# A change to a kernel

A Trainium2 kernel in Tile. Each change is traced through the code before it is run; then its result is given, and at the end why.

## The inputs

From the reference program:

~~~python
D_MODEL = 1024
BATCH = 1
SEQ = 256
DEPTH = 2
DEC_BATCH = 1
DEC_SEQ = 1024
PAST_LEN = 256
GRID_W = 64
N_MIXERS = 2
N_GLA = (DEPTH + 1) // 2
N_ATT = DEPTH // 2
GLA_HEADS = 4
GLA_DK = D_MODEL // 2 // GLA_HEADS
GLA_DV = D_MODEL // GLA_HEADS
GLA_RANK = 16
GLA_TAU = 16.0
GLA_CHUNK = 64
GLA_QD = GLA_HEADS * GLA_DK
GLA_VD = GLA_HEADS * GLA_DV
GLA_IN = 2 * GLA_QD + 2 * GLA_VD
HEAD_DIM = 128
ATT_HEADS = D_MODEL // HEAD_DIM
ATT_KV_HEADS = ATT_HEADS // 4
ATT_QD = ATT_HEADS * HEAD_DIM
ATT_KD = ATT_KV_HEADS * HEAD_DIM
ATT_IN = 2 * ATT_QD + 2 * ATT_KD
Q_BLOCK = 128
ROPE_THETA = 10000.0
EPS = 1e-6
kernel_name = "hybrid_gla_gqa_diffusion_step"
_drawn_inputs = setup_inputs
def setup_inputs(seed: int = 0) -> dict:
    key = jax.random.key(seed)
    ks = jax.random.split(key, 24)
    f32 = jnp.float32
    nrm = lambda k, shape, s: jax.random.normal(k, shape, f32) * s
    return {
        "x_prompt": nrm(ks[0], (BATCH, SEQ, D_MODEL), 1.0),
        "x_sample": nrm(ks[1], (DEC_BATCH, DEC_SEQ, D_MODEL), 1.0),
        "state_gla": nrm(ks[2], (DEC_BATCH, N_GLA, 2, GLA_HEADS, GLA_DK, GLA_DV), 1.0),
        "cache_k": nrm(ks[3], (DEC_BATCH, N_ATT, PAST_LEN, ATT_KV_HEADS, HEAD_DIM), 1.0),
        "cache_v": nrm(ks[4], (DEC_BATCH, N_ATT, PAST_LEN, ATT_KV_HEADS, HEAD_DIM), 1.0),
        "c": nrm(ks[5], (DEC_BATCH, D_MODEL), 1.0),
        "c_ctx": nrm(ks[6], (D_MODEL,), 1.0),
        "norm_g": 1.0 + nrm(ks[7], (DEPTH, D_MODEL), 0.1),
        "w_ada": nrm(ks[8], (DEPTH, D_MODEL, 3 * D_MODEL), 0.5 * D_MODEL ** -0.5),
        "b_ada": nrm(ks[9], (DEPTH, 3 * D_MODEL), 0.02),
        "gla_w_in": nrm(ks[10], (N_GLA, D_MODEL, GLA_IN), D_MODEL ** -0.5),
        "gla_wa1": nrm(ks[11], (N_GLA, 2, D_MODEL, GLA_RANK), D_MODEL ** -0.5),
        "gla_wa2": nrm(ks[12], (N_GLA, 2, GLA_RANK, GLA_QD), GLA_RANK ** -0.5),
        "gla_ba": nrm(ks[13], (N_GLA, 2, GLA_QD), 0.1),
        "gla_onorm": 1.0 + nrm(ks[14], (N_GLA, GLA_DV), 0.1),
        "gla_w_out": nrm(ks[15], (N_GLA, GLA_VD, D_MODEL), GLA_VD ** -0.5),
        "att_w_in": nrm(ks[16], (N_ATT, D_MODEL, ATT_IN), D_MODEL ** -0.5),
        "att_qnorm": 1.0 + nrm(ks[17], (N_ATT, HEAD_DIM), 0.1),
        "att_knorm": 1.0 + nrm(ks[18], (N_ATT, HEAD_DIM), 0.1),
        "att_w_out": nrm(ks[19], (N_ATT, ATT_QD, D_MODEL), ATT_QD ** -0.5),
    }
def setup_inputs(seed=0):
    import zlib
    import numpy as np
    out = dict(_drawn_inputs(seed))
    spreads = {}
    factors = {'state_gla': 8.0, 'cache_k': 8.0, 'cache_v': 8.0, 'gla_onorm': 2.789, 'att_qnorm': 8.0}
    for name, (base, spread) in spreads.items():
        noise = np.random.default_rng([zlib.crc32(name.encode()), seed]).standard_normal(out[name].shape)
        drawn = base * np.exp(spread * noise) if base else spread * noise
        out[name] = __import__('jax').numpy.asarray(drawn.astype(out[name].dtype))
    for name, factor in factors.items():
        out[name] = (out[name] * factor).astype(out[name].dtype)
    return out
~~~

## The kernel

This version passes the check below. Parts that the changes do not touch are left out, as marked.

~~~python
from contextlib import ExitStack, contextmanager
import concourse.bass as bass
import concourse.tile as tile
from concourse import mybir
from concourse._compat import with_exitstack
F16 = mybir.dt.float16
BF16 = mybir.dt.bfloat16
F32 = mybir.dt.float32
I32 = mybir.dt.int32
AF = mybir.ActivationFunctionType
ALU = mybir.AluOpType
AX = mybir.AxisListType
PSUM = bass.MemoryType.PSUM
DRAM = bass.MemoryType.DRAM
P = 128
D = 1024
KT = D // P
TP, TS = 256, 1024
T = TP + TS
NT = T // P
NTP = TP // P
PAST = 256
GH, DK, DV, RANK = 4, 128, 256, 16
# ... lines 24 to 36 left out
OUT = (1, 0, 2, 3, 4)
# ... lines 38 to 60 left out
class K:
    def __init__(self, ctx, tc, I, O, dbg=None):
        self.ctx, self.tc, self.nc, self.I, self.O, self.dbg = ctx, tc, tc.nc, I, O, dbg or {}
        self.n, self.held = 0, {}
        self.ahead = {}
    def pool(self, name, bufs=1, space=None, ctx=None, side=None):
# ... lines 67 to 72 left out
    def t(self, pool, shape, dt, tag, bufs=None):
        self.n += 1
        kw = {} if bufs is None else {"bufs": bufs}
        return pool.tile(shape, dt, tag=tag, name=f"{tag}_{self.n}", **kw)
    def bank(self, tag, bufs=None):
        if tag in self.held:
            return self.held.pop(tag)
        return self.t(self.ps, [P, 512], F32, tag, 2 if tag == "mm" else bufs)
    @contextmanager
    def later(self, name):
        n = LATER.get(name, 0)
        self.tc.cur_priority += n
        yield
        self.tc.cur_priority -= n
    def pow2(self, mx, n=1, cross=True):
        nc, sp = self.nc, self.small
        if cross:
            ps = self.bank(self.p2_bank)
            up = mx.bitcast(BF16)
            one = self.ident.bitcast(BF16)[:, 1 : 2 * P : 2]
# ... lines 93 to 97 left out
            m = self.t(sp, [P, n], F32, "p2m")
            nc.vector.tensor_reduce(m, ps[:, 0 : n * P].rearrange("p (n k) -> p n k", n=n), AX.X, ALU.max)
        else:
            m = mx
        m2 = self.t(sp, [P, n], F32, "p2c")
        nc.vector.tensor_scalar_max(m2, m, 1e-30)
        e = self.t(sp, [P, n], I32, "p2e")
        nc.vector.tensor_scalar(e, m2.bitcast(I32), 0x7F800000, None, ALU.bitwise_and)
        s = self.t(sp, [P, n], I32, "p2s")
        nc.vector.tensor_scalar(s, e, -1, C268, ALU.mult, ALU.add)
# ... lines 108 to 115 stand in the diff
            self.nc.vector.tensor_scalar(o, a, b, const, ALU.mult, ALU.mult)
        return o
    def rstd(self, ssq, n, tag):
        nc = self.nc
        w = ssq.shape[1]
        a = self.t(self.sm, [P, w], F32, tag + "a")
        nc.vector.tensor_scalar(a, ssq, 1.0 / n, EPS, ALU.mult, ALU.add)
        r = self.t(self.sm, [P, w], F32, tag)
# ... lines 124 to 131 left out
    def hT(self, k, a, n):
# ... lines 133 to 142 left out
    def scale(self, st):
        nc = self.nc
        mx = self.t(self.small, [P, 4], F32, "wmx")
# ... lines 146 to 152 left out
    def fill_out(self, w, st):
        nc = self.nc
        mx = self.t(self.small, [P, 2, 2], F32, "wmx")
        par = st.rearrange("p (q b j) n -> p q b j n", q=2, j=2)
        for q in range(2):
            for b in range(2):
                nc.vector.tensor_reduce(
                    mx[:, q, b : b + 1], par[:, q, :, b, :], AX.XY, ALU.max, apply_absolute_value=True
                )
        o2 = self.onorm.unsqueeze(1).to_broadcast([P, 2, 2])
        nc.vector.tensor_tensor(mx, mx, o2, ALU.mult)
# ... lines 164 to 170 stand in the diff
                hi, lo = (t.rearrange("p (q b j) n -> p q b j n", q=2, j=2)[:, q, :, b, :] for t in w[0:2])
                nc.scalar.activation(hi, par[:, q, :, b, :], AF.Copy, scale=so[:, b : b + 1])
                nc.vector.scalar_tensor_tensor(lo, par[:, q, :, b, :], so[:, b : b + 1], hi, ALU.mult, ALU.subtract)
# ... lines 174 to 185 left out
        s, inv = self.scale(st)
# ... lines 187 to 201 left out
    def wload(self, name, place, later=None):
        d, inv = self.ahead.pop(name)
# ... lines 204 to 211 left out
    def logsig(self, x, n, tag="ls"):
        nc = self.nc
        u = self.t(self.ew, [P, n], F32, tag)
        nc.scalar.activation(u, x, AF.Abs)
        nc.scalar.activation(u, u, AF.Exp, scale=-1.0)
        nc.scalar.activation(u, u, AF.Ln, bias=1.0)
        nc.vector.scalar_tensor_tensor(u, x, 0.0, u, ALU.min, ALU.subtract)
        return u
    def silu(self, x, n, tag="ls"):
        nc = self.nc
# ... lines 222 to 243 stand in the diff
        for k, r in enumerate(rows):
# ... lines 245 to 249 left out
        m = self.t(self.p1, [P, 512], F32, "mod")
        nc.scalar.copy(m[:, 0:256], ps[:, 0:256])
        nc.vector.tensor_copy(m[:, 256:512], ps[:, 256:512])
        ps = self.bank("cs")
# ... lines 254 to 262 stand in the diff
        return l, b, to
    def gemv(self, l, b, to):
        nc = self.nc
        ps = self.bank("mm")
        for k in range(KT):
            j = k % 4
            nc.tensor.matmul(
                ps[32 * j : 32 * j + 32, 0:256], self.cst[:, k, :], to[:, k, :],
                start=k < 4, stop=k >= 4, tile_position=(0, 32 * j), skip_group_check=True,
# ... lines 272 to 321 stand in the diff
        for j in range(2):
            self.nc.sync.dma_start(self.gbr[j], self.gb_d[j, i : i + 1, :].to_broadcast([P, D]))
    def mod_tile(self, i, x, parts, after=None):
        nc = self.nc
        hi, lo = parts
        ssq = self.t(self.sm, [P, 1], F32, "nt_s")
        nc.scalar.activation(hi, x, AF.Square, accum_out=ssq)
        r = self.rstd(ssq, D, "nt_r")
        g, b = self.gbr
        with ExitStack() as c:
            if after is not None:
                c.enter_context(self.tc.issue_after(after))
            nc.vector.scalar_tensor_tensor(x, x, r, g, ALU.mult, ALU.mult)
            cuts = [slice(512 * j, 512 * j + 512) for j in range(2)]
            for a in cuts:
                nc.vector.tensor_tensor(x[:, a], x[:, a], b[:, a], ALU.add)
            for a in cuts:
                nc.scalar.copy(hi[:, a], x[:, a])
                nc.vector.tensor_tensor(lo[:, a], x[:, a], hi[:, a], ALU.subtract)
        for t, p in ((self.hT_hi, hi), (self.hT_lo, lo)):
            nc.sync.dma_start_transpose(t[:, :, i * P : i * P + P], p)
# ... lines 343 to 349 stand in the diff
        for j, x in enumerate(xs):
            last = nc.vector.tensor_scalar(x, x, r[:, j : j + 1], None, ALU.mult)
        return last.ins
    def transpose(self, xs, k, tag):
        ps = self.bank(tag)
        for j, x in enumerate(xs):
            self.nc.tensor.transpose(ps[:, j * P : j * P + P], x[:, k * P : k * P + P], self.ident)
        return ps[:, 0 : len(xs) * P]
    def modulate(self, xT, k, t0, act=False, h=None):
# ... lines 359 to 365 left out
        last = nc.scalar.activation(h, xT, AF.Identity, scale=g, bias=b)
        if act:
            last = nc.scalar.copy(hi, h)
# ... lines 369 to 371 left out
    def gla_consts(self):
        nc, I = self.nc, self.I
        load = nc.gpsimd.dma_start
# ... lines 375 to 377 left out
        self.cum = self.t(self.gcp, [P, 2, 130], F16, "cum")
        self.mask = self.t(self.gcp, [P, 2, P], I32, "mask")
        self.onorm = self.t(self.gcp, [P, 2], F32, "onorm")
        self.sum3 = self.t(self.gcp, [96, 96], F32, "sum3")
# ... lines 382 to 391 left out
    def gla_tables(self):
        load, I = self.nc.sync.dma_start, self.I
# ... lines 394 to 397 left out
    def split_rank(self, w1, w2):
        nc = self.nc
        mx = self.t(self.small, [P, 2], F32, "wmx")
# ... lines 401 to 403 left out
        s, inv = self.pow2(mx, 2)
# ... lines 405 to 413 left out
        self.inv_rank = self.t(self.gcp, [P, 2], F32, "inv_rk")
# ... lines 415 to 431 stand in the diff
    def rank(self, c, t=None):
# ... lines 433 to 435 left out
        ps = self.bank("mm")
        for k in range(KT):
            hh, hl = self.hT(k, a, n)
            for j, (x, y) in enumerate(((hi, hh), (lo, hh), (hi, hl))):
# ... lines 440 to 448 left out
        ps = self.bank("mm")
# ... lines 450 to 453 left out
    def qk_piece(self, h, which, c, wq):
        hi, lo, _ = wq
        a, n = CHUNKS[c]
        o = 256 * which + 128 * (h % 2)
        ps = self.bank("mm")
# ... lines 459 to 462 left out
        self.nc.scalar.activation(out, ps, AF.Copy, scale=self.inv_qk[h // 2][which])
# ... lines 464 to 474 left out
        for which, ps in enumerate(banks):
# ... lines 476 to 489 left out
    def value_gate(self, h, i, w):
        a, b = 0 if h < GH else DV, 2 * DV if h > 0 else DV
        ps = self.bank("mm")
        with self.later("vg"):
            self.tok_proj(i, [t[:, :, a:b] for t in w[0:2]], ps[:, a:b])
        if h < GH:
            v = self.t(self.tl, [P, DV], F32, "v", bufs=3)
# ... lines 497 to 503 stand in the diff
            return x
    def qkcol(self, h, which, i):
        for c, (a, n) in enumerate(CHUNKS):
            if a <= i * P < a + n:
                return self.qk[h][which][c][:, i * P - a : i * P - a + P]
    def decay(self, h, i):
        nc = self.nc
        z = self.bank("z")[:, 0 : 2 * DK]
        with self.later("z"):
# ... lines 513 to 519 left out
        nc.scalar.activation(u, u, AF.Ln, bias=1.0)
# ... lines 521 to 547 left out
    def intra(self, i, st):
# ... lines 549 to 566 left out
        at = self.t(self.tl, [P, P], F32, "at", bufs=2)
# ... lines 568 to 588 left out
    def scan(self, h, i, d, prev, u, eb, tag):
# ... lines 590 to 597 left out
        if prev is None:
            s0 = self.t(self.ew, [P, DV], F32, "s0", bufs=1)
# ... lines 600 to 626 left out
        sc, wc = self.scan(h, i, c, prev, st["u"], st["eb"], "c")
# ... lines 628 to 638 left out
        ssq = self.t(self.sm, [P, 1], F32, "ossq")
# ... lines 640 to 663 left out
        self.jobs = []
    def gla(self, wq, w, filler):
# ... lines 666 to 693 left out
        for h in range(GH + 1):
# ... lines 695 to 698 left out
            for n, i in enumerate(order):
                slot = h * NT + n
# ... lines 701 to 765 left out
    def residual(self, i, lhs, wo, inv, x, banks=None, cuts=(512, 512), out=None):
        nc = self.nc
        g = self.gt[:, 0 if i < NTP else 1, :]
        b = 0
        for j, n in enumerate(cuts):
            ps = (banks[j] if banks else self.bank("y", 4))[:, 0:n]
            self.pieces(ps, lhs, wo, b, n)
            a = slice(b, b + n)
            nc.vector.scalar_tensor_tensor(ps, ps, inv, g[:, a], ALU.mult, ALU.mult)
            last = nc.vector.tensor_tensor(x[:, a], ps, x[:, a], ALU.add).ins
            if out is not None:
                nc.scalar.dma_start(out[:, a], x[:, a])
            b += n
        return last
# ... lines 780 to 786 left out
    def out_prep(self, i, og, parts):
        nc = self.nc
        mx = self.t(self.small, [P, 1], F32, "wm1")
        nc.vector.tensor_reduce(mx, og, AX.X, ALU.max, apply_absolute_value=True)
        s, inv = self.pow2(mx, cross=False)
        hi, lo = parts
        nc.scalar.activation(hi, og, AF.Copy, scale=s)
        self.last = nc.vector.scalar_tensor_tensor(lo, og, s, hi, ALU.mult, ALU.subtract).ins
        to = [t[:, :, i * P : i * P + P] for t in (self.hT_hi, self.hT_lo)]
        nc.sync.dma_start_transpose(to[0], hi)
        nc.sync.dma_start_transpose(to[1], lo)
        return *to, inv
    def gla_out(self, wo, early, n0):
# ... lines 800 to 806 stand in the diff
        def load(n):
            if n < NT:
                xs[n] = self.t(self.xp, [P, D], F32, "xr", bufs=4)
                (nc.gpsimd if n < n0 + 2 else nc.sync).dma_start(xs[n], xrow(self.I, order[n]))
        load(n0)
        load(n0 + 1)
        for n in range(len(early), n0 + 4):
            rows[n] = self.out_load(order[n])
        ckv = self.att_load()
# ... lines 816 to 846 stand in the diff
                for j, (hi, lo) in enumerate((
                    [t[:, :, 256:512] for t in self.nw[0:2]], (half[:, 0], half[:, 1])
                )):
                    b = slice(256 * j, 256 * j + 256)
                    nc.sync.dma_start(hi, d[:, 0, :, b])
# ... lines 852 to 859 stand in the diff
# ... lines 860 to 862 left out
        return wkv[0]
    def head_rms(self, x):
        nc = self.nc
        n = x.shape[1]
        ssq = self.t(self.sm, [P, n], F32, "hssq")
# ... lines 868 to 918 left out
    def att_load(self):
        nc, I, ap = self.nc, self.I, self.ap
# ... lines 921 to 931 left out
    def att_setup(self, ck, cv):
# ... lines 933 to 942 left out
        s, inv = self.pow2(m, 4)
# ... lines 944 to 955 left out
    def key_setup(self, ck, cv, inv):
        nc, ap = self.nc, self.ap
        self.inv_k = self.mulcol(self.inv_h, inv[0], ap, "inv_k")
        self.inv_av = self.mulcol(self.inv_h, inv[1], ap, "inv_av")
        sv = self.t(ap, [P, 1], F32, "sv")
        t = self.t(self.sm, [P, 1], I32, "sv_i", bufs=1)
        nc.vector.tensor_scalar(t, self.inv_av.bitcast(I32), -1, (254 - 26) << 23, ALU.mult, ALU.add)
        nc.vector.tensor_tensor(sv, t.bitcast(F32), self.asc[:, 3:4], ALU.min)
        self.psv = self.mulcol(self.inv_av, sv, ap, "psv")
        t2 = self.t(self.sm, [P, 1], I32, "sv_j", bufs=1)
        nc.vector.tensor_scalar(t2, sv.bitcast(I32), -1, (254 - 14) << 23, ALU.mult, ALU.add)
        self.inv_o = self.t(ap, [P, 1], F32, "inv_o")
        nc.vector.tensor_copy(self.inv_o, t2.bitcast(F32))
        for t in range(2):
            a = slice((8 + t) * P, (9 + t) * P)
            self.split_transpose(ck[:, t], self.asc[:, 1:2], self.kT[:, :, a])
        cv = cv.rearrange("p t h d -> p t (h d)")
        nc.scalar.activation(self.vh[:, 8:10, :], cv, AF.Copy, scale=sv)
        nc.vector.scalar_tensor_tensor(self.vl[:, 8:10, :], cv, sv, self.vh[:, 8:10, :], ALU.mult, ALU.subtract)
# ... lines 975 to 977 left out
        ps = self.bank("kv" if i >= NTP else "mm")
# ... lines 979 to 997 left out
        ps = self.tok_proj(i, wq, self.bank("mm"))
# ... lines 999 to 1018 left out
    def scores(self, h, c, j, q, PT):
# ... lines 1020 to 1023 left out
        S = (self.S0 or self.t(self.ps, [P, 1536], F32, "S"))[:, 0:nk]
# ... lines 1025 to 1033 left out
        mx = self.t(self.sm, [P, 1], F32, "smx")
        last = nc.vector.tensor_reduce(mx, S, AX.X, ALU.max).ins
        nb = self.t(self.sm, [P, 1], F32, "snb")
        nc.scalar.activation(nb, mx, AF.Copy, scale=self.nsexp)
# ... lines 1038 to 1041 left out
        self.last = last
        self.put_off = p, den, PT, j, nk
    def rest(self, after=None):
# ... lines 1045 to 1050 left out
        p, den, PT, j, nk = self.put_off
# ... lines 1052 to 1064 left out
    def gateT(self, h, c, w, inv):
        hi, lo, _ = w
        g0 = (h % 4) * HD
        ps = self.bank("mm")[:, 0:256]
        self.mm3(ps, lambda k: (hi[:, k, g0 : g0 + HD], lo[:, k, g0 : g0 + HD]), lambda k: self.hT(k, 256 * c, 256))
        x = self.t(self.ew, [P, 256], F32, "gx")
        self.nc.scalar.activation(x, ps, AF.Copy, scale=inv[h % 4 // 2])
        self.silu(x, 256)
        return x
    def values(self, h, c, PT, g):
        nc = self.nc
        v0, nt = (10, 2) if c == 0 else (0, 10)
        kv = h // (AH // KVH)
        a = slice(kv * HD, kv * HD + HD)
        o = self.bank("mm")[:, 0:256]
        ph, pl = PT[:, 0:nt], PT[:, nt : 2 * nt]
        self.mm3(
            o, lambda t: (self.vh[:, v0 + t, a], self.vl[:, v0 + t, a]), lambda t: (ph[:, t, :], pl[:, t, :]), n=nt
        )
        og = self.t(self.ew, [P, 256], F32, "og")
        nc.vector.scalar_tensor_tensor(og, o, self.inv_o, g, ALU.mult, ALU.mult)
        nc.gpsimd.dma_start(self.og2_d[c, :, h, :], og)
    def load_w(self, name, place, later=None):
# ... lines 1088 to 1091 left out
        d, inv = self.ahead["q0"]
# ... lines 1093 to 1105 left out
        d, inv = self.ahead.pop("q0")
# ... lines 1107 to 1109 left out
        self.wg = [self.load_w("g0", (0, 2))]
    def query(self):
        if self.todo:
            p, c, j = self.todo.pop(0)
            t = self.queries(2 * c + j, *self.wq[p])
            self.half.append(t)
            self.q[(p, c, j)] = t[2]
            self.queries_out(t, 0)
    def query_rest(self):
        if self.half:
            self.queries_out(self.half.pop(), 1)
    def attention(self, wo, wk):
        self.S0, self.put_off = self.t(self.ps, [P, 1536], F32, "S"), None
        wq, wg, q, g = self.wq, self.wg, self.q, {}
        pend, later = [], []
# ... lines 1125 to 1127 left out
        wkv = [wk, (t[:, 0], t[:, 1], 256)]
        for n, (p, c) in enumerate(self.steps):
            if n == 1:
                wq.append(self.load_w("q1", 1, later))
            if n == 4:
                wg.append(self.load_w("g1", (2, 0), later))
            if n == 6:
                wo.append(self.wload("o0", (0, 2), later))
            if n == 9:
# ... lines 1137 to 1162 stand in the diff
                    first = self.ropet.rearrange("p a b d -> p (a b d)").bitcast(F16)
                    first = first.rearrange("p (j h t) -> p j h t", j=2, h=AH)
                    with self.tc.issue_after(self.last):
# ... lines 1166 to 1174 stand in the diff
        return og
    def out2_prep(self, og, parts):
        nc = self.nc
        hi, lo = parts
        mx = self.t(self.small, [P, 2], F32, "wmx")
        for j in range(2):
            nc.vector.tensor_reduce(
                mx[:, j : j + 1], og[:, 4 * j : 4 * j + 4], AX.XY, ALU.max, apply_absolute_value=True
            )
        m = self.t(self.small, [P, 1], F32, "wm1")
        nc.vector.tensor_tensor(m, mx[:, 0:1], mx[:, 1:2], ALU.max)
        s, inv = self.pow2(m)
# ... lines 1187 to 1192 left out
    def out_tile(self, c, j, x, wo, cuts=(512, 512)):
        hi, lo, inv = self.prep
        i, a = 2 * c + j, slice(j * P, j * P + P)
        self.nc.sync.dma_start(x, self.x1_d[i])
        S = self.t(self.ps, [P, 1536], F32, "S")
        banks = [S[:, 512 * b : 512 * b + 512] for b in range(3)]
        o = self.O[0][0, i * P : i * P + P, :] if i < NTP else self.O[1][0, (i - NTP) * P : (i - NTP) * P + P, :]
        self.residual(i, lambda k: (hi[:, k, a], lo[:, k, a]), wo, inv, x, banks, cuts, o)
# ... lines 1201 to 1212 left out
def emit(ctx, tc, I, O, dbg=None, stop=None):
    k = K(ctx, tc, I, O, dbg)
    nc = tc.nc
    load = nc.sync.dma_start
# ... lines 1217 to 1222 left out
    k.const = k.pool("const")
    k.small = k.pool("small", bufs=6)
    k.dram = k.pool("dram", space=DRAM)
    k.og_d = k.t(k.dram, [NT, P, D], F32, "og_d")
# ... lines 1227 to 1232 stand in the diff
    k.hT_lo = k.t(hp, [P, KT, T], F16, "hT_lo")
# ... lines 1234 to 1240 stand in the diff
    k.ada = k.pool("ada", ctx=over)
    with ExitStack() as c:
        k.qkp = k.pool("qkp", ctx=c)
        k.gcp = k.pool("gcp", ctx=c, side="right")
# ... lines 1245 to 1265 stand in the diff
                    x = k.t(k.p1, [P, D], F32, "x", bufs=4)
                    load(x, xrow(I, GROUPS[gi][0] + j))
                    xs.append(x)
                return xs
            xs = group(0)
# ... lines 1271 to 1273 left out
            for t in (*k.wtile(1)[0:2], *k.wtile(2)[0:2], k.hT_hi, k.hT_hi, k.hT_lo, k.hT_lo):
                a = 4096 * (len(to) % 2) if len(to) > 3 else 0
                t = t.rearrange("p k n -> p (k n)")[:, a : a + 4096].bitcast(F32)
# ... lines 1277 to 1283 stand in the diff
            for kk in range(KT):
                nc.vector.tensor_copy(xT[:, kk, :], k.transpose(xs, kk, ("z", "mm")[kk % 2]))
            with tc.issue_after(last):
# ... lines 1287 to 1296 left out
            late = [t.rearrange("p k n -> p (k n)").bitcast(F32) for t in k.wtile(2)[0:2]]
# ... lines 1298 to 1304 stand in the diff
            with tc.issue_after(act.ins), tc.issue_after(dve.ins):
# ... lines 1306 to 1314 left out
                k.normalise(zs, junk)
# ... lines 1316 to 1321 stand in the diff
        a, g0 = AH * HD, AH * HD + 2 * KVH * HD
        cols = [("kv", W[:, a : a + 512])]
        for b in range(2):
            cols += [(f"q{b}", W[:, 512 * b : 512 * b + 512]), (f"g{b}", W[:, g0 + 512 * b : g0 + 512 * b + 512])]
# ... lines 1326 to 1332 stand in the diff
                for kk in range(KT):
                    k.modulate(k.transpose(zs, kk, ("o", "U")[kk % 2]), kk, GROUPS[2][0], h=h[kk % 4])
            elif slot < 3:
                k.qk_piece(0, slot - 1, 2, wq)
            else:
                k.rank_sum(*k.rank(2, h[0]))
# ... lines 1339 to 1359 stand in the diff
                    k.w0 = k.wtile(0)
# ... lines 1361 to 1368 left out
                wo.append([*t, None])
# ... lines 1370 to 1386 left out
            if slot in EARLY:
                n = EARLY.index(slot)
                hT, lT, inv = prep[n]
# ... lines 1390 to 1400 left out
    with ExitStack() as ca:
# ... lines 1402 to 1415 left out
        wo = []
        k.ps = k.pool("ps4", 2, PSUM, ca)
        k.p2_bank = "mm"
# ... lines 1419 to 1437 left out
_OUTS = [
    ((1, TP, D), "float32"), ((1, TS, D), "float32"), ((1, 1, 2, GH, DK, DV), "float32"),
    ((1, 1, TP, KVH, HD), "float32"), ((1, 1, TP, KVH, HD), "float32"),
]
def _constants():
    import numpy as np
# ... lines 1444 to 1453 stand in the diff
    mb = np.concatenate([(s >= t) * 1.0 - (s >= half), s >= half, s < half], 1)
    cum = np.stack([mf, mb], 1).astype(np.float16) * np.float16(tau)
    mask = np.stack([(s <= t), (s >= t)], 1).astype(np.int32)
    nf = HD // 4
    freqs = (f32(10000.0) ** (-np.arange(nf, dtype=f32) / f32(nf))).astype(f32)
    pos = np.arange(TS)
    cs, sn = [], []
    for p in (pos // 64, pos % 64):
        a = p.astype(f32)[:, None] * freqs[None, :]
        c_, s_ = np.cos(a).astype(f32), np.sin(a).astype(f32)
        cs += [c_, c_]
        sn += [-s_, s_]
    rope = np.stack([np.concatenate(cs, 1), np.concatenate(sn, 1)], 0)
# ... lines 1467 to 1473 stand in the diff
    import numpy as np
    a, b, bias = given["gla_wa1"][0], given["gla_wa2"][0], given["gla_ba"][0]
    wa1 = a.reshape(2, KT, P, RANK).transpose(2, 1, 0, 3).reshape(P, KT, 2 * RANK)
    wa2 = np.zeros((98, 2, GQ), b.dtype)
    for d in range(2):
        for j in range(3):
            wa2[32 * j + 16 * d : 32 * j + 16 * d + 16, d] = b[d]
        wa2[96:98, d] = bias[d]
    out = {n: v for n, v in given.items() if n not in ("gla_wa1", "gla_wa2", "gla_ba")}
    out.update(gla_wa1=np.ascontiguousarray(wa1), gla_wa2=wa2)
    return out
def kernel(**inputs):
# ... lines 1486 to 1495 left out
    for name, a in given.items():
        arrays[f"in_{name}"] = a
        ins[name] = nc.dram_tensor(f"in_{name}", a.shape, _mybir.dt.from_np(a.dtype), kind="ExternalInput").ap()
    for i, (shape, dtype) in enumerate(_OUTS):
        outs.append(nc.dram_tensor(f"out_{i}", shape, _mybir.dt.from_np(_np.dtype(dtype)), kind="ExternalOutput").ap())
# ... lines 1501 to 1504 left out
~~~

## The check

Each version is built for the chip and then run in the instruction-level simulator with its race detector on. The run must end, and the outputs must be finite and agree with the reference within bounds. A version can fail by a data race, a semaphore race, a deadlock, NaN or inf, wrong values, a read of memory that it has not written, or a refusal by the build. The simulator fills memory that was never written with NaN and refuses most reads of bytes that still belong to an earlier tile. Tile gives a tile its slot at its first write; tiles of one tag take their slots in the order in which the code first writes them, while other ready work may be reordered; a deadlock over slots is found when the kernel is built.

## Change 1, to the kernel above

~~~diff
--- before.py
+++ after.py
@@ -108,8 +108,8 @@
         inv = self.t(sp, [P, n], I32, "p2i", bufs=12)
         nc.vector.tensor_scalar(inv, e, E14, None, ALU.subtract)
         return s.bitcast(F32), inv.bitcast(F32)
-    def mulcol(self, a, b, pool, tag, const=None):
-        o = self.t(pool, [P, 1], F32, tag)
+    def mulcol(self, a, b, pool, tag, const=None, bufs=None):
+        o = self.t(pool, [P, 1], F32, tag, bufs)
         if const is None:
             self.nc.vector.tensor_tensor(o, a, b, ALU.mult)
         else:
@@ -164,7 +164,7 @@
         m = self.t(self.small, [P, 1], F32, "wm1")
         nc.vector.tensor_reduce(m, mx, AX.XY, ALU.max, apply_absolute_value=True)
         s, w[2] = self.pow2(m)
-        so = self.t(self.small, [P, 2], F32, "wso")
+        so = self.t(self.small, [P, 2], F32, "wso", bufs=2)
         nc.vector.tensor_scalar(so, self.onorm, s, None, ALU.mult)
         for q in range(2):
             for b in range(2):
@@ -222,22 +222,21 @@
         u = self.logsig(x, n, tag)
         nc.scalar.activation(u, u, AF.Exp)
         nc.vector.tensor_tensor(x, x, u, ALU.mult)
-    def cond_vectors(self, rows, brow):
+    def cond_vectors(self, rows):
         nc, cp = self.nc, self.const
         ps = self.bank("z")
-        nc.tensor.transpose(ps[:, 0:32], rows, self.ident[0:32, 0:32])
-        nc.tensor.transpose(ps[:, 32:80], brow, self.ident[0:48, 0:48])
-        cT = self.t(cp, [P, 80], F32, "cT")
-        nc.vector.tensor_copy(cT, ps[:, 0:80])
-        self.gT = cT[:, 16:32]
-        self.bT = cT[:, 32:80]
-        c = self.t(cp, [P, 16], F32, "silu_c")
+        nc.tensor.transpose(ps[:, 0:40], rows, self.ident[0:40, 0:40])
+        cT = self.t(cp, [P, 40], F32, "cT")
+        nc.vector.tensor_copy(cT, ps[:, 0:40])
+        self.gT = cT[:, 16:24]
+        self.bT = cT[:, 24:40]
+        c = self.t(self.p1, [P, 16], F32, "silu_c")
         nc.vector.tensor_copy(c, cT[:, 0:16])
         self.silu(c, 16, "ls16")
         self.cst = self.t(cp, [P, KT, 32], F32, "cst")
         nc.vector.memset(self.cst, 0.0)
         nc.vector.tensor_copy(self.cst[:, :, 0:2], c.rearrange("p (i k) -> p k i", i=2))
-        self.modT = [self.t(cp, [P, 16, 2], F32, f"modT{l}") for l in range(2)]
+        self.modT = self.t(cp, [P, 16, 2], F32, "modT")
     def mod_rows(self, rows):
         nc = self.nc
         ps = self.bank("A")
@@ -254,9 +253,9 @@
         for b in range(4):
             nc.tensor.transpose(ps[:, b * P : b * P + P], m[:, b * P : b * P + P], self.ident)
         nc.vector.tensor_tensor(
-            self.modT[0].rearrange("p (j b) i -> p j b i", j=4),
+            self.modT.rearrange("p (j b) i -> p j b i", j=4),
             ps.rearrange("p (b j r) -> p j b r", b=4, j=4)[:, :, :, 0:2],
-            self.bT[:, 0:16].rearrange("p (j b) -> p j b", j=4).unsqueeze(3).to_broadcast([P, 4, 4, 2]), ALU.add,
+            self.bT.rearrange("p (j b) -> p j b", j=4).unsqueeze(3).to_broadcast([P, 4, 4, 2]), ALU.add,
         )
     def ada_load(self, l, b, to):
         self.nc.sync.dma_start(to, self.I["w_ada"][l, :, b * 256 : b * 256 + 256].rearrange("(k p) n -> p k n", p=P))
@@ -272,50 +271,63 @@
             )
         m = self.t(self.ew, [P, 256], F32, "mod", bufs=1)
         nc.scalar.copy(m, ps[:, 0:256])
-        return l, b, m
-    def mod_sum(self, l, b, m):
-        nc = self.nc
-        ps = self.bank("mm")
-        if b < 8:
-            for j in range(2):
-                o = 2 * j
-                nc.tensor.matmul(ps[:, o : o + 2], m[:, j * P : j * P + P], self.sel[:, 0:2], start=True, stop=True)
-            f = 2 * b
-            nc.vector.tensor_tensor(
-                self.modT[l][:, f : f + 2, :], ps[:, 0:4].rearrange("p (f i) -> p f i", i=2),
-                self.bT[:, 24 * l + f : 24 * l + f + 2].unsqueeze(2).to_broadcast([P, 2, 2]), ALU.add,
-            )
-        else:
-            a = 256 * (b - 8)
-            r = self.t(self.ew, [P, DV], F32, "s0", bufs=1)[0:2, :]
-            nc.sync.dma_start(r, self.I["b_ada"][l : l + 1, 2 * D + a : 2 * D + a + 256].to_broadcast([2, 256]))
-            nc.tensor.matmul(ps[0:2, 0:256], self.sel[:, 0:2], m, start=True, stop=True)
-            nc.vector.tensor_tensor(r, ps[0:2, 0:256], r, ALU.add)
-            nc.sync.dma_start(self.gt_d[l, :, a : a + 256], r)
-    def affine(self, l):
-        nc, sp = self.nc, self.const
-        mod = self.modT[l]
-        gb = self.t(sp, [P, 2, 2, KT], F32, f"gb{l}")
+        nc.sync.dma_start(self.md_d[l, :, 256 * b : 256 * b + 256], m)
+    def mod_load(self, l, s, n):
+        t = self.t(self.ew, [P, 256], F32, "mod", bufs=1)
+        md = t[:, 0 : 64 * n].rearrange("p (s j i k) -> p s j i k", s=n, j=4, i=2)
+        bias = t[:, 192 : 192 + 8 * n].rearrange("p (s k) -> p s k", s=n)
+        src = self.md_d[l].rearrange("(j r) (s p k) -> s r p j k", r=32, s=3, k=KT)
+        load = self.nc.sync.dma_start
+        for m in range(n):
+            for i in range(2):
+                load(md[:, m, :, i], src[s + m, i])
+        load(bias, self.I["b_ada"][l].rearrange("(s p k) -> p s k", s=3, k=KT)[:, s : s + n])
+        if n == 3:
+            load(t[:, 216:224], self.I["norm_g"][l].rearrange("(p k) -> p k", k=KT))
+        return l, md, bias, t[:, 216:224]
+    def mod_sum(self, md, bias, tag):
+        nc = self.nc
+        n = md.shape[1]
+        m = self.t(self.const, [P, n, 2, KT], F32, tag)
+        for a in range(n):
+            nc.vector.tensor_reduce(m[:, a], md[:, a].rearrange("p j i k -> p i k j"), AX.X, ALU.add)
+        nc.vector.tensor_tensor(m, m, bias.unsqueeze(2).to_broadcast([P, n, 2, KT]), ALU.add)
+        return m
+    def gate_store(self, l, m):
+        self.nc.sync.dma_start(self.gt_d[l].rearrange("i (p k) -> p i k", k=KT), m)
+    def gate_rows(self, l, md, bias, _):
+        self.gate_store(l, self.mod_sum(md, bias, "gm")[:, 0])
+    def mod_rows_out(self, l, md, bias, gn):
+        m = self.mod_sum(md, bias, "mod1")
+        self.gate_store(l, m[:, 2])
+        gb = self.t(self.const, [P, 2, 2, KT], F32, "gb1")
+        c = self.t(self.const, [P, 1], F32, "invh1")
+        s, inv = self.fit(m[:, 0], m[:, 1], gb[:, 0], gn.unsqueeze(1).to_broadcast([P, 2, KT]))
+        self.nc.vector.tensor_scalar(gb[:, 1], m[:, 0], s, None, ALU.mult)
+        self.nc.vector.tensor_scalar(gb[:, 0], gb[:, 0], s, None, ALU.mult)
+        self.nc.vector.tensor_copy(c, inv)
+        for j in range(2):
+            self.nc.sync.dma_start(self.gb_d[j].rearrange("i (p k) -> p i k", k=KT), gb[:, j])
+        self.inv_h1 = c
+    def fit(self, sh, sc, g, gn):
+        nc, sp = self.nc, self.small
+        nc.vector.scalar_tensor_tensor(g, sc, 1.0, gn, ALU.add, ALU.mult)
+        m = self.t(sp, [P, 2], F32, "wmx")
+        for j, t in enumerate((sh, g)):
+            nc.vector.tensor_reduce(m[:, j : j + 1], t, AX.XY, ALU.max, apply_absolute_value=True)
+        mx = self.t(sp, [P, 1], F32, "af_m", bufs=1)
+        nc.vector.scalar_tensor_tensor(mx, m[:, 1:2], 32.0, m[:, 0:1], ALU.mult, ALU.add)
+        return self.pow2(mx)
+    def affine(self):
+        nc, sp, mod = self.nc, self.const, self.modT
+        gb = self.t(sp, [P, 2, 2, KT], F32, "gb0")
         g, sh = (gb[:, j].rearrange("p i k -> p k i") for j in range(2))
-        gT = self.gT[:, 8 * l : 8 * l + 8].unsqueeze(2).to_broadcast([P, KT, 2])
-        nc.vector.scalar_tensor_tensor(g, mod[:, 8:16, :], 1.0, gT, ALU.add, ALU.mult)
-        m = self.t(self.small, [P, 2], F32, "wmx")
-        for j, t in enumerate((mod[:, 0:8, :], g)):
-            nc.vector.tensor_reduce(m[:, j : j + 1], t, AX.XY, ALU.max, apply_absolute_value=True)
-        mx = self.t(self.small, [P, 1], F32, "af_m", bufs=1)
-        nc.vector.scalar_tensor_tensor(mx, m[:, 1:2], 32.0, m[:, 0:1], ALU.mult, ALU.add)
-        s, inv = self.pow2(mx)
+        s, inv = self.fit(mod[:, 0:8, :], mod[:, 8:16, :], g, self.gT.unsqueeze(2).to_broadcast([P, KT, 2]))
         nc.vector.tensor_scalar(sh, mod[:, 0:8, :], s, None, ALU.mult)
         nc.vector.tensor_scalar(g, g, s, None, ALU.mult)
-        c = self.t(sp, [P, 1], F32, f"invh{l}")
+        c = self.t(sp, [P, 1], F32, "invh0")
         nc.vector.tensor_copy(c, inv)
-        return gb, g, sh, c
-    def affine_rows(self, gb):
-        ps = self.bank("mm")[0:32, 0:P]
-        self.nc.tensor.transpose(ps, gb.rearrange("p s i k -> p (s i k)"), self.ident)
-        r = self.t(self.ew, [P, 256], F32, "mod", bufs=1)[0:32, 0:P]
-        self.nc.vector.tensor_copy(r, ps)
-        self.nc.sync.dma_start(self.gb_d.rearrange("s i (k p) -> (s i k) p", p=P), r)
+        return g, sh, c
     def rows_load(self, i):
         t = self.gb.rearrange("p k n -> p (k n)").bitcast(F32)
         self.gbr = [t[:, D * j : D * j + D] for j in range(2)]
@@ -343,7 +355,7 @@
     def normalise(self, xs, junk):
         nc = self.nc
         n = len(xs)
-        ssq = self.t(self.sm, [P, n], F32, f"nt_s{n}")
+        ssq = self.t(self.sm, [P, n], F32, f"nt_s{n}", bufs=2)
         for j, x in enumerate(xs):
             nc.scalar.activation(junk, x, AF.Square, accum_out=ssq[:, j : j + 1])
         r = self.rstd(ssq, D, f"nt_r{n}")
@@ -415,17 +427,17 @@
         nc.vector.tensor_copy(self.inv_rank, inv)
     def rank_scales(self):
         nc, inv = self.nc, self.inv_rank
-        inv_r = self.mulcol(self.inv_h, inv[:, 0:1], self.small, "inv_r")
+        inv_r = self.mulcol(self.inv_h, inv[:, 0:1], self.small, "inv_r", bufs=1)
         self.sr = self.t(self.gcp, [P, 1], F32, "sr")
         nc.vector.tensor_scalar(self.sr, inv_r, 2.0 ** 14, 2.0 ** -25, ALU.mult, ALU.min)
-        one = self.t(self.small, [P, 2], F32, "one")
+        one = self.t(self.small, [P, 2], F32, "one", bufs=1)
         e = one.bitcast(I32)
         nc.vector.tensor_scalar(e[:, 0:1], inv_r.bitcast(I32), -1, 254 << 23, ALU.mult, ALU.add)
         nc.vector.tensor_scalar(e[:, 1:2], self.sr.bitcast(I32), -1, 254 << 23, ALU.mult, ALU.add)
-        row = self.mulcol(one[:, 0:1], self.sr, self.small, "one_r")
+        row = self.mulcol(one[:, 0:1], self.sr, self.small, "one_r", bufs=1)
         ones = self.r[96:98, :]
         nc.vector.tensor_scalar(ones, ones, row[96:98, :], None, ALU.mult)
-        t = self.mulcol(inv_r, one[:, 1:2], self.small, "inv_z")
+        t = self.mulcol(inv_r, one[:, 1:2], self.small, "inv_z", bufs=1)
         self.inv_z = self.mulcol(t, inv[:, 1:2], self.gcp, "inv_z")
         self.ninv_z = self.t(self.gcp, [P, 1], F32, "ninv_z")
         nc.vector.tensor_scalar(self.ninv_z, self.inv_z, -G_SCALE, None, ALU.mult)
@@ -497,7 +509,7 @@
             self.nc.scalar.activation(v, ps[:, 0:DV], AF.Copy, scale=self.inv_v[h])
             self.v[h][i] = v
         if h > 0:
-            x = self.t(self.ew, [P, DV], F32, "gx")
+            x = self.t(self.ew, [P, DV], F32, "gx", bufs=3)
             self.nc.scalar.activation(x, ps[:, DV:], AF.Copy, scale=self.inv_g[h - 1])
             with self.later("silu"):
                 self.silu(x, DV)
@@ -800,7 +812,7 @@
         nc = self.nc
         order = [2, 3, 4, 5, 6, 7, 8, 9, 0, 1]
         prep = dict(zip(order, early))
-        self.inv_h = self.mod1[3]
+        self.inv_h = self.inv_h1
         self.og = self.t(self.xp, [P, 2, D], F32, "og")
         half = self.t(self.xp, [P, 2, KT, 256], F16, "wkv")
         xs, rows = {}, {}
@@ -816,31 +828,40 @@
         for n in range(n0, NT):
             i = order[n]
             if n == NT - 1:
-                self.query_rest()
+                with self.later("x.qr"):
+                    self.query_rest()
                 with self.tc.issue_after(self.pe):
-                    self.query()
-                self.key_tile(order[n - 2], wkv)
-                self.query_rest()
+                    with self.later("x.q"):
+                        self.query()
+                with self.later("x.key8"):
+                    self.key_tile(order[n - 2], wkv)
+                with self.later("x.qr"):
+                    self.query_rest()
             hT, lT, inv = prep.pop(i)
             x = xs.pop(n)
-            last = self.residual(i, lambda k: (hT[:, k, :], lT[:, k, :]), wo, inv, x)
+            with self.later("x.res"):
+                last = self.residual(i, lambda k: (hT[:, k, :], lT[:, k, :]), wo, inv, x)
             nc.gpsimd.dma_start(self.x1_d[i], x)
             self.last = last
             with self.tc.issue_after(last):
                 if n + 2 in rows:
-                    prep[order[n + 2]] = self.out_prep(*rows.pop(n + 2))
+                    with self.later("x.prep"):
+                        prep[order[n + 2]] = self.out_prep(*rows.pop(n + 2))
             load(n + 2)
             if n + 4 in range(len(early), NT):
                 rows[n + 4] = self.out_load(order[n + 4])
             t = self.t(self.xp, [P, 2, D], F16, "hl", bufs=2)
             if i == 0:
                 self.rows_load(0)
-            self.mod_tile(i, x, (t[:, 0], t[:, 1]), self.last)
+            with self.later("x.mod"):
+                self.mod_tile(i, x, (t[:, 0], t[:, 1]), self.last)
             for j in {3: (0,), 4: (1, 2), 5: (3,), 6: (4,), 7: (5,), 8: (6,)}.get(n, ()):
-                self.key_tile(order[j], wkv)
+                with self.later("x.key"):
+                    self.key_tile(order[j], wkv)
             if n == 8:
                 with self.tc.issue_after(self.pe):
-                    self.query()
+                    with self.later("x.q"):
+                        self.query()
             if n == n0:
                 d, inv = self.ahead["kv"]
                 wkv = []
@@ -852,8 +873,10 @@
                     nc.sync.dma_start(lo, d[:, 1, :, b])
                     wkv.append((hi, lo, 256))
                 with self.tc.issue_after(last):
-                    self.att_setup(*ckv)
-                    self.key_setup(*ckv, inv)
+                    with self.later("x.setup"):
+                        self.att_setup(*ckv)
+                    with self.later("x.kset"):
+                        self.key_setup(*ckv, inv)
             if n == 4:
                 self.q0 = self.t(self.wp, [P, KT, 512], F16, "whi2")
                 nc.sync.dma_start(self.q0, self.ahead["q0"][0][:, 0])
@@ -1137,26 +1160,37 @@
                 wo.append(self.wload("o1", 1, later))
             for e in range(4):
                 h = 4 * p + e
+                at = ("a0." if n == 0 and e < 2 else "a9." if n == 9 else "a.")
                 if later:
                     self.nc.sync.dma_start(*later.pop(0))
                 PT = self.t(self.sp, [P, 20, 256], F16, "PT", bufs=3)
-                self.scores(h, c, 0, q[(p, c, 0)], PT)
+                with self.later(at + "s0"):
+                    self.scores(h, c, 0, q[(p, c, 0)], PT)
                 if e % 2 == 0:
-                    self.query()
-                    self.rest()
-                    self.scores(h, c, 1, q[(p, c, 1)], PT)
+                    with self.later(at + "q"):
+                        self.query()
+                    with self.later(at + "rest"):
+                        self.rest()
+                    with self.later(at + "s1"):
+                        self.scores(h, c, 1, q[(p, c, 1)], PT)
                 else:
-                    self.query_rest()
+                    with self.later(at + "qr"):
+                        self.query_rest()
                 if len(pend) == 2:
-                    self.values(*pend[0], g.pop(pend.pop(0)[0]))
+                    with self.later(at + "val"):
+                        self.values(*pend[0], g.pop(pend.pop(0)[0]))
                 else:
-                    self.key_tile(len(pend), wkv)
+                    with self.later(at + "key"):
+                        self.key_tile(len(pend), wkv)
                 if e % 2 == 1:
-                    self.scores(h, c, 1, q[(p, c, 1)], PT)
+                    with self.later(at + "s1"):
+                        self.scores(h, c, 1, q[(p, c, 1)], PT)
                 pend.append((h, c, PT))
                 if e % 2 == 1:
-                    g.update({i: self.gateT(i, c, *wg[p]) for i in (h - 1, h)})
-                    self.rest()
+                    with self.later(at + "gate"):
+                        g.update({i: self.gateT(i, c, *wg[p]) for i in (h - 1, h)})
+                    with self.later(at + "rest"):
+                        self.rest()
                 if n == 9 and e == 0:
                     row = self.out2_load(OUT[0])
                 if n == 9 and e == 1:
@@ -1166,9 +1200,11 @@
                         self.prep = self.out2_prep(row, (first[:, 0], first[:, 1]))
         self.fold_gate(*self.gate_load(1), wo[0][2] + wo[1][2])
         wo[:] = [(hi, lo, 512) for hi, lo, _ in wo]
-        self.out_tile(OUT[0], 0, self.t(self.sp, [P, TS + PAST], F32, "p")[:, 0:D], wo)
+        with self.later("z.out"):
+            self.out_tile(OUT[0], 0, self.t(self.sp, [P, TS + PAST], F32, "p")[:, 0:D], wo)
         for t in pend:
-            self.values(*t, g.pop(t[0]))
+            with self.later("z.val"):
+                self.values(*t, g.pop(t[0]))
     def out2_load(self, c):
         og = self.t(self.wst, [P, AH, 256], F32, "wst")
         self.nc.sync.dma_start(og, self.og2_d[c])
@@ -1227,6 +1263,7 @@
     k.x1_d = k.t(k.dram, [NT, P, D], F32, "x1_d")
     k.og2_d = k.t(k.dram, [5, P, AH, 256], F32, "og2_d")
     k.gt_d = k.t(k.dram, [2, 2, D], F32, "gt_d")
+    k.md_d = k.t(k.dram, [2, P, 3 * D], F32, "md_d")
     k.gb_d = k.t(k.dram, [2, 2, D], F32, "gb_d")
     hp = k.pool("hp")
     k.hT_hi = k.t(hp, [P, KT, T], F16, "hT_hi")
@@ -1234,7 +1271,6 @@
     k.wst = k.pool("wst", bufs=2)
     k.wp = k.pool("wp")
     k.ident = k.t(k.const, [P, P], F32, "ident")
-    k.sel = k.t(k.const, [P, 2], F32, "sel")
     k.mhalf = k.t(k.const, [P, 16], F32, "mhalf")
     nc.vector.memset(k.mhalf, -0.5)
     over = ctx.enter_context(ExitStack())
@@ -1245,21 +1281,19 @@
         k.ew = k.pool("ew2", bufs=2, ctx=c, side="right")
         k.sm = k.pool("sm2", bufs=4, ctx=c, side="right")
         k.ps = k.pool("ps2", 1, PSUM, c)
-        k.p2_bank = "z"
+        k.p2_bank = "o"
         banks = ("z", "cs", "A", "kt", "U", "o")
         k.gla_init()
         with ExitStack() as c1:
             k.p1 = k.pool("p1", ctx=c1)
             k.hw = k.p1
             small = nc.scalar.dma_start
-            rows = k.t(k.p1, [32, P], F32, "rows")
-            brow = k.t(k.p1, [48, P], F32, "brow")
+            rows = k.t(k.p1, [40, P], F32, "rows")
             small(rows[0:8, :], I["c_ctx"].rearrange("(k p) -> k p", p=P))
             small(rows[8:16, :], I["c"].rearrange("b (k p) -> (b k) p", p=P))
             small(k.ident, I["k_ident"])
-            small(rows[16:32, :], I["norm_g"].rearrange("l (k p) -> (l k) p", p=P))
-            small(brow, I["b_ada"].rearrange("l (k p) -> (l k) p", p=P))
-            small(k.sel, I["k_sel"])
+            small(rows[16:24, :], I["norm_g"][0].rearrange("(k p) -> k p", p=P))
+            small(rows[24:40, :], I["b_ada"][0, 0 : 2 * D].rearrange("(k p) -> k p", p=P))
             def group(gi):
                 xs = []
                 for j in range(GROUPS[gi][1]):
@@ -1277,7 +1311,7 @@
                 load(t, I["w_ada"][0, len(to) * P : len(to) * P + P, 0 : 2 * D])
                 to.append(t)
             w = k.gla_consts()
-            k.cond_vectors(rows, brow)
+            k.cond_vectors(rows)
             junk = k.t(k.p1, [P, D], F16, "junk")
             last = k.normalise(xs, junk)
             xT = k.t(k.p1, [P, KT, 512], F32, "xT")
@@ -1298,7 +1332,7 @@
             zs = [late[0][:, D * j : D * j + D] for j in range(2)]
             for j, x in enumerate(zs):
                 load(x, xrow(I, GROUPS[2][0] + j))
-            _, k.gs, k.sh, k.inv_h = k.affine(0)
+            k.gs, k.sh, k.inv_h = k.affine()
             for kk in range(KT):
                 act, dve = k.modulate(xT[:, kk, :], kk, GROUPS[0][0], kk % 2 == 1)
             k.fold_qk(0, wq)
@@ -1316,6 +1350,7 @@
             k.qk_pair(0, 1, wq)
             k.rank_sum(*nxt)
             k.rank_sum(*k.rank(1))
+        k.p2_bank = "z"
         k.tl = k.pool("tl", ctx=c)
         k.spl = k.pool("spl", ctx=c)
         W, W2 = I["att_w_in"][0], I["att_w_out"][0]
@@ -1326,7 +1361,7 @@
         cols += [(f"o{b}", W2[:, 512 * b : 512 * b + 512]) for b in range(2)]
         cols = [(n, j, w[:, 256 * j : 256 * j + 256]) for n, w in cols for j in range(2)]
         queue = [(0, b) for b in (8, 9, 10, 11)] + [(1, b) for b in (4, 5, 6, 7, 0, 1, 2, 3, 8, 9, 10, 11)]
-        wo, part, prep, held, xs = [], [], [], [], []
+        wo, gm, prep, held, xs = [], [], [], [], []
         def prompt(slot):
             h = [late[1][:, 512 * j : 512 * j + 512] for j in range(4)]
             if slot == 0:
@@ -1339,21 +1374,19 @@
         def filler(slot):
             if slot < 4:
                 prompt(slot)
-            if part:
-                k.mod_sum(*part.pop())
+            if slot in (9, 34):
+                gm.append(k.mod_load(*((0, 2, 1) if slot == 9 else (1, 0, 3))))
+            if slot in (10, 35):
+                k.jobs.append(((k.gate_rows if slot == 10 else k.mod_rows_out), *gm.pop()))
             if slot % 2 == 0:
                 if held:
-                    part.append(k.gemv(*held.pop()))
+                    k.gemv(*held.pop())
             elif queue:
                 held.append(k.ada_load(*queue.pop(0), k.t(k.ada, [P, KT, 256], F32, "wada")))
             if cols and slot in AHEAD:
                 with tc.issue_after(first):
                     name, j, ap = cols.pop(0)
                     k.jobs.append((k.split_ahead, name, j, k.stage(ap)))
-            if slot == 34:
-                k.jobs.append((lambda: setattr(k, "mod1", k.affine(1)),))
-            if slot == 35:
-                k.jobs.append((k.affine_rows, k.mod1[0]))
             if slot in WO:
                 b = WO.index(slot)
                 if b == 0:
@@ -1444,10 +1477,6 @@
     s = np.arange(P)[:, None]
     t = np.arange(P)[None, :]
     f32 = np.float32
-    sel = np.zeros((P, 2), f32)
-    for j in range(4):
-        for i in range(2):
-            sel[32 * j + i, i] = 1
     half = P // 2
     tau = -1.0 / (16.0 * G_SCALE)
     mf = np.concatenate([(s <= t) * 1.0 - (s < half), s < half, s >= half], 1)
@@ -1467,7 +1496,7 @@
     rope = rope.reshape(2, TS // P, P, HD).transpose(2, 0, 1, 3)
     sum3 = np.tile(np.eye(32, dtype=f32), (3, 3))
     return {
-        "k_ident": np.eye(P, dtype=f32), "k_sum3": sum3, "k_sel": sel, "k_cum": np.ascontiguousarray(cum),
+        "k_ident": np.eye(P, dtype=f32), "k_sum3": sum3, "k_cum": np.ascontiguousarray(cum),
         "k_mask": np.ascontiguousarray(mask), "k_rope": np.ascontiguousarray(rope),
     }
 def _layout(given):
~~~

### Trace

1. Hunks in order.
- `mulcol` gains `bufs`.
- `wso` goes to 2 slots.
- `cond_vectors` takes one 40-row tile, `silu_c` moves to `p1`, and `modT` is a single tile.
- `mod_rows` uses the new names.
- `gemv` stores `m` to DRAM `md_d`. New are `mod_load`, `gate_store`, `gate_rows`, `mod_rows_out` and `fit`, `mod_sum` is rewritten, and `affine` serves layer 0 only.
- `nt_s{n}` gets 2 slots; `inv_r`, `one`, `one_r`, `inv_z` get 1; `gx` gets 3.
- `gla_out` and `attention` gain `later` wrappers, and `inv_h1` replaces `mod1[3]`.
- `emit` adds `md_d`, drops `sel` and `brow`, sets `p2_bank` to "o" and then "z", and reworks the filler jobs.

2. `cond_vectors`. Rows 0:8 hold `c_ctx`, 8:16 `c`, 16:24 `norm_g[0]`, 24:40 `b_ada[0, 0:2D]` (2048/128 = 16 rows). All 40 partitions are written before the transpose with `self.ident[0:40, 0:40]`, which yields [128, 40]. `gT` is 8 columns and `bT` 16, so `"p (j b) -> p j b", j=4` gives 4×4 as the add needs. `silu_c` is last read by the copy into `cst`, inside `c1`, so `p1` outlives it.

3. `gemv`. Does `md_d` get all bytes that are read later? The four column tiles write partitions 0..127, because `cst` has 32 columns with a memset to zero, so `m` is whole. The store target `md_d[l, :, 256*b : 256*b+256]` has shape [128, 256]. The queue has 4 + 12 = 16 blocks, loaded at odd slots 1, 3, ..., 31 and multiplied at even slots 2, 4, ..., 32. Blocks (0, 8..11) are stored at slots 2, 4, 6, 8 and cover columns 2048..3071. `mod_load(0, 2, 1)` at slot 9 reads only `src[2, i]`, the same columns. All twelve layer-1 blocks are stored by slot 32, and `mod_load(1, 0, 3)` comes at slot 34. Every byte read was stored earlier in program order, and Tile tracks the dependency through the DRAM tile and waits on the store.

4. Layout of `mod_load`. With n = 3, `md` takes 64·3 = 192 floats (3×4×2×8), `bias` takes 192:216, and the norm 216:224, inside 256. With n = 1, `md` takes 0:64 and `bias` 192:200; columns 216:224 stay unwritten, and `gate_rows` takes them as `_` without a read. The source `"(j r) (s p k) -> s r p j k"` at `[s+m, i]` is [128, 4, 8]; `md[:, m, :, i]` is [128, 4, 8]. Row 32j+i is condition i of partial sum j, which matches `gemv`.

5. `mod_sum` and `fit`. The reduce reads `"p i k j"` [128, 2, 8, 4] over X into [128, 2, 8], fp32 in SBUF. The bias broadcast is [128, n, 2, 8]. The section order is shift, scale, gate: `m[:, 0]`, `m[:, 1]`, `m[:, 2]`. `gb[:, 0]` becomes (scale+1)·norm and then is scaled by `s`; `gb[:, 1]` is shift·`s`. `rows_load` reads `gb_d[0]` as g and `gb_d[1]` as b, so the order agrees. Channel p·8+k is used in bias, norm, `md`, `gt_d` and `gb_d` alike; the old layout k·128+p stays in layer 0's `mod_rows` and `affine`, where `gT`, `bT` and `modT` still use it. In `affine`, `sh` and `g` are [128, 8, 2] views as before, and `return g, sh, c` fits `k.gs, k.sh, k.inv_h`.

6. Can the single "mod" slot deadlock? Tile A is first written at slot 9 by the loads. `filler(10)` appends the `gate_rows` job and then calls `gemv`, whose `nc.scalar.copy(m, ps[:, 0:256])` needs the slot; A's readers, in the job, are traced later. So the copy waits for A's release, which waits for the reduce and bias add. Those need A's loads, which need `gemv(8)`'s store to DRAM to finish, and a slot of `gm` in `const`, whose tag is used once. None of these needs the new `m` or the PSUM bank it holds back. `mm` has two banks, so one stays usable by other work meanwhile. Other ready work may go ahead of the copy. The lines that run the jobs are left out; nothing printed makes the reduce depend on `gemv(10)`. At slot 34 the last `gemv` (slot 32) is already behind and no later `mod` tile is written, so no reversal occurs there.

7. Are the job results there when read? `inv_h1` is set by a Python call in the slot-35 job, and `gla_out` reads it after the loop. The removed code evaluated `k.mod1[0]` in `filler(35)`, having queued its setter at slot 34, so a job runs within about one slot. `gt_d[0]` is now stored at about slot 10 instead of 9; the lines that load the layer-0 gate are left out. `gb_d` is read by `rows_load` in `gla_out`.

8. PSUM. `pow2` in `c1` uses tag "o", a bank in `ps2`; `k.p2_bank = "z"` is restored before the filler, whose `prompt(0)` uses "o" and "U". The visible `c1` lines use "z", "mm", "A" and "cs"; whether the left-out ones use "o" is not shown. Between two tiles of a one-slot tag such as "o" Tile waits for the release.

9. Slot counts. `rank_scales` fills `inv_r`, `one`, `one_r` and `inv_z` once each in its body, and each value is consumed there. `nt_s{n}` is dead after `rstd`. `so` is consumed within `fill_out`. `gx` takes 1024 bytes per partition more. Against it go 24 small slots from `small` and 4 from `nt_s4` and `nt_s2`. In `const`, `cT` loses 160 bytes, `silu_c` 64, one `modT` 128 and `sel` its slot; `gm` adds 64 and `mod1` 192. At 32 bytes a small slot this is 768 + 128 + 128 = 1024, equal to the growth. The total cannot be formed from the printed lines, but the net is zero.

10. `later` wrappers. They change only `cur_priority`, by `LATER.get(name, 0)`; names absent from the table add 0. The table is not in the diff. The local list `later` in `attention` does not hide the method `self.later`. Program order and data are unchanged, and `issue_after` scopes remain.

11. Removed names: `k_sel`, `sel`, `brow`, `part` and `mod1` have no visible remaining use. `mod_sum`'s old use of `mm` and `s0` goes with its block, and no wait that other code relied on goes with it.

12. No fault was found. The riskiest access is the `mod` slot shared by the slot-9 load and `gemv(10)`; it closes because the reads in `mod_sum` do not depend on the new `m`. The remaining doubt lies in space and in the unseen job loop. The forecast is a pass.

Verdict before the run: it passes the check (chance of passing: 82 in 100).

### Result

The version passed the check. It also gave the right result on a Trainium2 chip.

## Why change 1 passed

A near version was refused by the build:

~~~text
ValueError: Not enough space for pool "spl" with 4 kb per partition, max_allocated=0 in MemoryType.SB. There was 3.09375 kb per partition left
  Pool allocated at kernel.py:72
  line 1531, in kernel: emit(tc, ins, outs)
~~~

From that version to this one:

~~~diff
--- before.py
+++ after.py
@@ -109,6 +109,6 @@
         nc.vector.tensor_scalar(inv, e, E14, None, ALU.subtract)
         return s.bitcast(F32), inv.bitcast(F32)
-    def mulcol(self, a, b, pool, tag, const=None):
-        o = self.t(pool, [P, 1], F32, tag)
+    def mulcol(self, a, b, pool, tag, const=None, bufs=None):
+        o = self.t(pool, [P, 1], F32, tag, bufs)
         if const is None:
             self.nc.vector.tensor_tensor(o, a, b, ALU.mult)
@@ -165,5 +165,5 @@
         nc.vector.tensor_reduce(m, mx, AX.XY, ALU.max, apply_absolute_value=True)
         s, w[2] = self.pow2(m)
-        so = self.t(self.small, [P, 2], F32, "wso")
+        so = self.t(self.small, [P, 2], F32, "wso", bufs=2)
         nc.vector.tensor_scalar(so, self.onorm, s, None, ALU.mult)
         for q in range(2):
@@ -231,5 +231,5 @@
         self.gT = cT[:, 16:24]
         self.bT = cT[:, 24:40]
-        c = self.t(cp, [P, 16], F32, "silu_c")
+        c = self.t(self.p1, [P, 16], F32, "silu_c")
         nc.vector.tensor_copy(c, cT[:, 0:16])
         self.silu(c, 16, "ls16")
@@ -356,5 +356,5 @@
         nc = self.nc
         n = len(xs)
-        ssq = self.t(self.sm, [P, n], F32, f"nt_s{n}")
+        ssq = self.t(self.sm, [P, n], F32, f"nt_s{n}", bufs=2)
         for j, x in enumerate(xs):
             nc.scalar.activation(junk, x, AF.Square, accum_out=ssq[:, j : j + 1])
@@ -428,15 +428,15 @@
     def rank_scales(self):
         nc, inv = self.nc, self.inv_rank
-        inv_r = self.mulcol(self.inv_h, inv[:, 0:1], self.small, "inv_r")
+        inv_r = self.mulcol(self.inv_h, inv[:, 0:1], self.small, "inv_r", bufs=1)
         self.sr = self.t(self.gcp, [P, 1], F32, "sr")
         nc.vector.tensor_scalar(self.sr, inv_r, 2.0 ** 14, 2.0 ** -25, ALU.mult, ALU.min)
-        one = self.t(self.small, [P, 2], F32, "one")
+        one = self.t(self.small, [P, 2], F32, "one", bufs=1)
         e = one.bitcast(I32)
         nc.vector.tensor_scalar(e[:, 0:1], inv_r.bitcast(I32), -1, 254 << 23, ALU.mult, ALU.add)
         nc.vector.tensor_scalar(e[:, 1:2], self.sr.bitcast(I32), -1, 254 << 23, ALU.mult, ALU.add)
-        row = self.mulcol(one[:, 0:1], self.sr, self.small, "one_r")
+        row = self.mulcol(one[:, 0:1], self.sr, self.small, "one_r", bufs=1)
         ones = self.r[96:98, :]
         nc.vector.tensor_scalar(ones, ones, row[96:98, :], None, ALU.mult)
-        t = self.mulcol(inv_r, one[:, 1:2], self.small, "inv_z")
+        t = self.mulcol(inv_r, one[:, 1:2], self.small, "inv_z", bufs=1)
         self.inv_z = self.mulcol(t, inv[:, 1:2], self.gcp, "inv_z")
         self.ninv_z = self.t(self.gcp, [P, 1], F32, "ninv_z")
~~~

The tightest place is SBUF space when pool "spl" is allocated. The near version was refused there: the message says it wanted 4 kb per partition and 3.09375 kb was left, so 4096 − 3168 = 928 bytes were missing.

The lines that differ return that much. SBUF tiles are padded to 32 bytes per partition, by Tile's documented padding. In `small`, made with `bufs=6`, `"wso", bufs=2` frees 4 slots, and `bufs=1` on `inv_r`, `one`, `one_r` and `inv_z` frees 20: 24 × 32 = 768 bytes. `f"nt_s{n}", bufs=2` frees two slots in each of two sizes (likely 4 and 2, since `GROUPS` is not printed): 128. `self.t(self.p1, [P, 16], F32, "silu_c")` takes 64 bytes out of `const`; `p1` belongs to `c1`, which closes before `spl` is opened. The sum is 960, so 32 bytes should remain, and dropping any one of these savings would fall short again.

The fewer slots are safe: `rank_scales` and `fill_out` use up their small tiles in their own bodies, `nt_s{n}` is read by `rstd` at once, and `silu_c` is last read by the copy into `cst`.

The trace in hindsight. Step 9 decided the space question: 768 + 128 + 128 = 1024 saved, against 1024 bytes for the third `gx` slot. The recount agrees; its second 128 is the net of `const`, 160 + 64 + 128 + 32 − 64 − 192. The near version's message fits the same 32-byte slots.

The result settles the doubts left open: space, the unseen job loop that must set `inv_h1` before `gla_out` reads it, the left-out users of bank "o", and the shared "mod" slot of step 6. Steps 7, 8 and 10 leaned in part on left-out lines: the job loop and the gate load, the users of "o", and the `LATER` table.

To carry over. When a change adds a slot to a large tag and cuts slots of many small ones, add up both sides in padded bytes per partition, counting only pools open when the tightest pool is allocated, here `spl`. Then check that each tag cut to fewer slots is used up before its next first write.
